# A change to a kernel

A Trainium2 kernel in raw Bass. Each change is traced through the code before it is run; then its result is given, and at the end why.

## The inputs

From the reference program:

~~~python
D_MODEL = 1024
BATCH = 1
SEQ = 1024
DEPTH = 2
DEC_BATCH = 8
DEC_SEQ = 1
PAST_LEN = 1024
PAGE_SIZE = 128
N_A_LAYERS = DEPTH // 2
N_B_LAYERS = DEPTH - N_A_LAYERS
D_RNN = D_MODEL
LRU_HEADS = 8
LRU_BLOCK = D_RNN // LRU_HEADS
LRU_CONV_W = 4
LRU_C = 8.0
N_HEADS = 16
HEAD_DIM = 64
N_KV_HEADS = 4
GROUP = N_HEADS // N_KV_HEADS
Q_WIDTH = N_HEADS * HEAD_DIM
L_CMP = 32
D_CMP = 16
CMP_HIDDEN = 128
L_SEL = 64
TOP_N = 8
WINDOW = 512
Q_BLOCK = 128
ROT_DIM = HEAD_DIM // 4
ROPE_THETA = 500000.0
N_KV_SLOTS = 4
D_FF = 3 * D_MODEL
FFN_CONV_W = 3
N_MOD = 6
EPS = 1e-6
NEG_INF = -1e30
FORCED_SCORE = 1e6
kernel_name = 'hawk_nsa_yoco_decode_step'
~~~

The reference program's inputs, by name, type and shape:

~~~text
x_prompt: float32 [1, 1024, 1024]
x_sample: float32 [8, 1, 1024]
c_prompt: float32 [1, 1024]
c_sample: float32 [8, 1024]
cache_nsa_kv: float32 [80, 128, 4, 4, 64]
page_table: int32 [8, 8]
state_nsa_win: float32 [8, 512, 2, 4, 64]
state_lru_h: float32 [1, 8, 1024]
state_lru_conv: float32 [1, 8, 3, 1024]
state_ffn_conv: float32 [2, 8, 2, 6144]
w_mod: float32 [2, 1024, 6144]
b_mod: float32 [2, 6144]
g_norm: float32 [2, 4, 1024]
w_lru_in: float32 [1, 1024, 2048]
b_lru_in: float32 [1, 2048]
w_lru_conv: float32 [1, 4, 1024]
b_lru_conv: float32 [1, 1024]
w_lru_gate: float32 [1, 2, 8, 128, 128]
b_lru_gate: float32 [1, 2, 1024]
lru_lambda: float32 [1, 1024]
w_lru_out: float32 [1, 1024, 1024]
g_kv: float32 [1024]
w_mod_kv: float32 [1024, 2048]
b_mod_kv: float32 [2048]
w_kv: float32 [1024, 1536]
pe_cmp: float32 [2, 32, 64]
w_cmp1: float32 [2, 2048, 128]
b_cmp1: float32 [2, 128]
w_cmp2: float32 [2, 128, 64]
w_nsa_qg: float32 [1, 1024, 1072]
w_nsa_out: float32 [1, 1024, 1024]
w_ffn_in: float32 [2, 1024, 6144]
w_ffn_conv: float32 [2, 3, 6144]
b_ffn_conv: float32 [2, 6144]
w_ffn_out: float32 [2, 3072, 1024]
~~~

## The kernel

This version passes the check below. Parts that the changes do not touch are left out, as marked.

~~~python
import numpy as np
import concourse.bass as bass
from concourse import mybir
F32 = mybir.dt.float32
F32R = mybir.dt.float32r
I32 = mybir.dt.int32
ALU = mybir.AluOpType
ACT = mybir.ActivationFunctionType
AXX = mybir.AxisListType.X
ds = bass.ds
P = 128
D = 1024
KT = D // P
NPR = 1024
NS = 8
TOK = NPR + NS
NCH = 3
CH = TOK // NCH
NC = 1 + NS
WIDE = TOK + NC + 3
CW = WIDE // NCH
DFF = 3 * D
FT = DFF // P
PAIRS = 4
CHUNKS = FT // PAIRS
# ... lines 26 to 52 left out
def c3(ap):
    return ap.rearrange("p (c n) -> p c n", c=NCH)
# ... lines 55 to 57 left out
def rolled(eng, first, last, body):
    body(first)
    if last - first == 2:
        body(first + 1)
    elif last - first > 2:
        with eng.Fori(first + 1, last) as i:
            body(i)
def build(nc, a, o):
# ... lines 66 to 73 left out
    REG = 4 * KT * TOK
# ... lines 75 to 79 left out
    w_hi = [sb(f"w_hi{i}", [P, 1024], F32R) for i in range(2)]
    w_lo = [sb(f"w_lo{i}", [P, 1024], F32R) for i in range(2)]
# ... lines 82 to 86 left out
    rms = sb("rms", [P, TOK])
# ... lines 88 to 119 left out
    SS = [view("s_hi", 0, [P, KT, TOK], F32R), view("s_lo", 3, [P, KT, TOK], F32R)]
# ... lines 121 to 126 left out
    O0 = view("O0", 0, [P, KT, TOK])
    G = [view("g_hi", 1, [P, PAIRS, TOK], F32R), view("g_lo", 1, [P, PAIRS, TOK], F32R, REG // 2)]
# ... lines 129 to 135 left out
    F = pack([("ua", [P, WIDE + 2], F32), ("ub", [P, WIDE + 2], F32), ("wsum", [P, 48], F32), ("bq", [P, 2], F32), ("za", [P, TOK], F32), ("zb", [P, TOK], F32),
# ... lines 137 to 175 left out
    OC = view("oc", 2, [P, KT, TOK])
# ... lines 177 to 206 left out
    PA = nc.alloc_psum_tensor("PA", [P, NCH, 512], F32).ap()
    PB = nc.alloc_psum_tensor("PB", [P, NCH, 512], F32).ap()
    PC = nc.alloc_psum_tensor("PC", [P, 512], F32).ap()
    PD = nc.alloc_psum_tensor("PD", [P, 512], F32).ap()
    PS = [PA, PB]
    S = {}
    def sem(n):
        if n not in S:
            S[n] = nc.alloc_semaphore(n)
        return S[n]
# ... lines 217 to 226 left out
    def rows_of(pe, landed, bank, cs=csil, tiles=mt, loaded="mt_in"):
# ... lines 228 to 248 left out
    def row_out(act, p, bank, rows=mr):
        act.wait_ge(sem("md_rows"), p + 1)
        after(act, sem("md_fold"), p)
        act.activation(rows, bank[:, 0:2 * P].rearrange("p (e n) -> p e n", n=P), ACT.Copy).then_inc(sem("md_ev"), 1)
    def add_bias(dve, d0, n, src, folded):
        t = d0 + FIRST
        dst = modT[:, t:t + n, :] if isinstance(d0, int) else modT[:, ds(t, n), :]
# ... lines 256 to 289 left out
    GB = [(PC[:, 0:CH], PD[:, 0:CH]), (PA[:, 0, 0:CH], PA[:, 1, 0:CH]), (PA[:, 2, 0:CH], PB[:, 0, 0:CH])]
# ... lines 291 to 293 left out
    def square(act, n, k, src):
# ... lines 295 to 297 left out
        act.activation(c3(out) if src.ndim == 3 else out, src, ACT.Square).then_inc(sem("nsq_ready"), 1)
# ... lines 299 to 303 left out
    def warm(pe, bank, products):
        for _ in range(products):
            pe.matmul(bank[:, 0:P], ident, ident, start=True, stop=True, skip_group_check=True)
    def stats(pe, n, evicted):
        warm(pe, PC, {1: 12, 3: 26, 5: 12, 7: 16}[n])
        pe.wait_ge(*evicted)
        pe.wait_ge(sem("acc_added"), 7 * (n // 2) + 7)
        acc = sq_of(n, 0)
        for c in range(KT + 1):
            t = min(c * P, TOK - P)
            mm = pe.matmul(PA[:, 0, c:c + 1], acc[:, t:t + P], ones[:, 0:1], start=True, stop=True, skip_group_check=True)
        mm.then_inc(sem("col_sums"), 1)
        pe.wait_ge(sem("rst_ready"), n // 2 + 1)
        if n < 7:
            after(pe, sem("md_add"), 9 if n == 1 else 0)
            for c in (KT, 0, 1, 2, 3, 4, 5, 6, 7):
                out = PB[:, 2, 0:P] if c == KT else PCD[c // 4][:, c % 4 * P:(c % 4 + 1) * P]
                mm = pe.transpose(out, rst[:, c:c + 1].broadcast_to([P, P]), ident)
                if c in (3, 7):
                    mm.then_inc(sem("rms_spread"), 1)
            warm(pe, PA[:, 1, :], {1: 20, 3: 20, 5: 20}[n])
        else:
            for c in range(KT + 1):
                mm = pe.transpose(PB[:, c // 4, c % 4 * P:(c % 4 + 1) * P], rst[:, c:c + 1].broadcast_to([P, P]), ident)
            mm.then_inc(sem("rms_spread"), 1)
    FFN_EV = {0: 24, 1: 72 + 12 + 9 + 8}
    FFN_DONE = {0: 24, 1: 149}
    def ffn_vec(l, name, k, f):
        return v(name, f + (l * 144 + k * 48 if name == "w_ffn_conv" else l * 48))
    def ffn_act(act, l):
        E0, D0, t0 = FFN_EV[l], FFN_DONE[l], (T_FFN0, T_FFN1)[l]
        act.wait_ge(sem("x_spill"), (64, 192)[l])
        def pair(c, p, mod):
            n = c * PAIRS + (p + FT * l)
            for b, u in enumerate(("ua", "ub")):
                if p == 0:
# ... lines 340 to 352 stand in the diff
        t0 = (T_FFN0, T_FFN1)[l]
        D0 = FFN_DONE[l]
        dve.wait_ge(sem("x_spill"), (64, 192)[l])
        taps = [vec[:, VC["w_ffn_conv"] + l * 144 + k * 48:VC["w_ffn_conv"] + l * 144 + (k + 1) * 48] for k in range(3)]
        dve.tensor_tensor(F["wsum"], taps[0], taps[1], ALU.add)
        dve.drain()
        dve.tensor_tensor(F["wsum"], F["wsum"], taps[2], ALU.add)
        dve.wait_ge(sem("st_in"), 32 + 16 * (l + 1))
        fst, fsc = F["fst"], F["fsc"]
        tmp = F["g32"][:, 0:48 * NS].rearrange("p (a b) -> p a b", b=NS)
        dve.tensor_tensor(fsc, fst[:, :, 0, :], vb("w_ffn_conv", l * 144, 48, NS), ALU.mult)
        dve.tensor_tensor(tmp, fst[:, :, 1, :], vb("w_ffn_conv", l * 144 + 48, 48, NS), ALU.mult)
        dve.drain()
        dve.tensor_tensor(fsc, fsc, tmp, ALU.add)
        dve.drain()
        dve.tensor_tensor(fsc, fsc, vb("b_ffn_conv", l * 48, 48, NS), ALU.add)
        dve.drain()
        dve.wait_ge(sem("rms_out"), (1, 3)[l])
        def column(ap, f):
            return ap[:, f:f + 1] if isinstance(f, int) else ap[:, ds(f, 1)]
        def conv(c, p, n, f):
            for b, (u, z) in enumerate(((F["ua"], F["za"]), (F["ub"], F["zb"]))):
# ... lines 375 to 382 stand in the diff
                dve.drain()
                dve.tensor_scalar(z[:, 0:NPR], u[:, 2:2 + NPR], ffn_vec(l, "w_ffn_conv", 2, f + b * FT), bq, ALU.mult, ALU.add)
                dve.tensor_tensor(u[:, 2 + NPR:2 + TOK], u[:, 2 + NPR:2 + TOK], shifts, ALU.add)
                dve.tensor_scalar(tail[:, 0:2], u[:, NPR:NPR + 2], shift, None, ALU.add)
                dve.drain()
                dve.scalar_tensor_tensor(z[:, 0:NPR], u[:, 1:1 + NPR], ffn_vec(l, "w_ffn_conv", 1, f + b * FT),
                                         z[:, 0:NPR], ALU.mult, ALU.add)
                dve.scalar_tensor_tensor(z[:, NPR:TOK], u[:, 2 + NPR:2 + TOK], ffn_vec(l, "w_ffn_conv", 2, f + b * FT),
# ... lines 391 to 398 stand in the diff
            dve.tensor_tensor(F["g32"], F["gel"], F["zb"], ALU.mult)
            dve.drain()
# ... lines 401 to 415 stand in the diff
                acc_add(dve, (3, 7)[l], KT - 1)
        def chunk(c):
            for p in range(PAIRS):
# ... lines 419 to 433 stand in the diff
            prepare(dve, 7)
        sums_out(CHUNKS - 1, "last")
        dve.drain()
    def ffn_pe(pe, tile, norm_tiles, l):
        t0 = (T_FFN0, T_FFN1)[l]
        E0, V0, D0 = FFN_EV[l], 48 * l, FFN_DONE[l]
        def products(ws, ps, acts, k, w0, first, last):
            whi, wlo = w_hi[ws], w_lo[ws]
            for n, (w, x) in enumerate(((whi, acts[0]), (whi, acts[1]), (wlo, acts[0]))):
                for c in range(NCH):
                    mm = pe.matmul(PS[ps][:, c, 0:CH], w[:, w0:w0 + P], x[:, k, c * CH:(c + 1) * CH],
                                   start=(first and n == 0), stop=(last and n == 2))
            return mm
        def up(c, p, w, ws=None):
# ... lines 448 to 468 stand in the diff
            for d in range(1 if last_chunk else 0, 4):
                pe.wait_ge(sem("w_split"), w + d + 1)
                for b in range(2):
# ... lines 472 to 478 stand in the diff
                norm_tiles(t0, D0, (1, 4)[l], E0 - 1, (2, 6)[l])
            else:
                up(0, p, t0 + 2 * p, WX[0] if p == 1 else None)
            if l == 0:
                if p == 0:
                    pe.wait_ge(sem("rms_out"), 1)
                ffn_mod(pe, 0, p)
        def chunk(c, mod):
            w = (c - 1) * 12 + (t0 + 8)
            up(c, 0, w)
            if mod:
                ffn_mod(pe, c, 0)
            down(c - 1, w + 2)
            for p in range(1, PAIRS):
                up(c, p, w + 4 + 2 * p)
                if mod:
                    ffn_mod(pe, c, p)
        for c in range(1, CHUNKS - 1):
            chunk(c, l == 0)
        if l == 0:
            fold_of(pe, 32, PD[:, 6 * NC:8 * NC])
        chunk(CHUNKS - 1, False)
        down(CHUNKS - 1, t0 + 68, True)
# ... lines 502 to 512 left out
    PCD = [PC, PD]
    def kv_act(act):
# ... lines 515 to 520 left out
        for n in range(12):
# ... lines 522 to 525 left out
            act.wait_ge(sem("tile_done"), KV_DONE + n + 1)
# ... lines 527 to 529 left out
            act.activation(c3(kb[n % 2]), PS[n % 2][:, :, 0:CW], ACT.Copy).then_inc(sem("ev_act"), 1)
# ... lines 531 to 540 left out
    def kv_pe(pe, tile, norm_tiles, first_tiles):
# ... lines 542 to 558 left out
        for n in range(2, 12):
            pe.wait_ge(sem("w_split"), T_KV + n + 1)
            pe.wait_ge(sem("ev_act"), KV_EV + n - 1)
# ... lines 562 to 571 left out
    def kv_dve(dve):
# ... lines 573 to 576 left out
        def scaled(n):
            k = kb[n % 2]
            dve.wait_ge(sem("ev_act"), KV_EV + n + 1)
# ... lines 580 to 584 left out
        def used(n):
# ... lines 586 to 592 left out
            elif n in ROT:
# ... lines 594 to 597 left out
                for c in range(3):
                    u = USE[n] + c
                    dve.wait_ge(sem("aux_done"), u + 1)
                    cs = slice(c * CH, (c + 1) * CH)
                    dve.tensor_tensor(kx[:, cs], PCD[u % 2][:, 0:CH], sinT[:, cs], ALU.mult).then_inc(sem("aux_used"), 1)
# ... lines 603 to 628 left out
        dve.wait_ge(sem("tile_done"), KV_DONE + 12)
# ... lines 630 to 642 left out
    def edge_lo(dve, shift):
        dve.tensor_tensor(HB[1][:, :, NPR:TOK], ts, HB[0][:, :, NPR:TOK].bitcast(F32), ALU.subtract)
        dve.tensor_copy(HB[1][:, :, WIDE - 3:WIDE], mrows(shift)[:, :, 0:3])
        dve.tensor_tensor(HB[1][:, :, TOK:TOK + NC], mrows(shift), HB[0][:, :, TOK:TOK + NC].bitcast(F32),
                          ALU.subtract).then_inc(sem("edge_lo"), 1)
        dve.drain()
    def lo_row(dve, hn, scale, k):
        dve.wait_ge(sem("hi_done"), 8 * hn + k + 1)
        dve.scalar_tensor_tensor(HB[1][:, k, 0:NPR], X[:, k, 0:NPR], mcol(scale, k), HB[0][:, k, 0:NPR].bitcast(F32),
                                 ALU.mult, ALU.subtract).then_inc(sem("h_ready"), 1)
    def lo_rows(dve, hn, n, scale):
        root = NB[NREG[n]][f"t0_{NREG[n]}"][:, 0:256]
        for k in range(KT):
            lo_row(dve, hn, scale, k)
            if k == 3:
                dve.wait_ge(sem("sqrt_done"), n + 1)
                dve.reciprocal(root, root)
                dve.reciprocal(rms[:, NPR:TOK], rms[:, NPR:TOK]).then_inc(sem("rms_inverted"), 1)
# ... lines 661 to 663 left out
    def q_hi(act, first, last):
        for k in range(first, last):
            if k < KT - 1:
                act.wait_ge(sem("hb_free"), k + 1)
            else:
                act.wait_ge(sem("tile_done"), KV_DONE + 12)
            hi_row(act, 7, k)
    def norm_act(act, n, x_done, scale):
# ... lines 672 to 681 left out
        act.activation(rms[:, NPR:TOK], PD[:, 0:NS], ACT.Sqrt, bias=deps).then_inc(sem("sqrt_done"), 1)
        act.wait_ge(sem("rms_spread2"), n // 2)
        act.activation(rms[:, 0:512], PC, ACT.Copy)
        act.activation(rms[:, 512:1024], PD, ACT.Copy).then_inc(sem("rms_out"), 1)
    Q_EV, Q_DONE = 84, 132
    def q_pe(pe, tile):
        for n in range(2, 9):
            pe.wait_ge(sem("w_split"), T_Q + n + 1)
            pe.wait_ge(sem("ev_act"), Q_EV + n - 1)
# ... lines 691 to 695 left out
        pe.transpose(PD[0:NS, 0:48], rms[0:48, NPR:TOK], ident[0:48, 0:48]).then_inc(sem("gt_done"), 1)
    def q_rows(n):
        return XQ[:, n * TOK:n * TOK + WIDE] if n < 8 else kx
    def q_act(act):
        act.wait_ge(sem("x_spill"), 128)
        for n in range(9):
            act.wait_ge(sem("tile_done"), Q_DONE + n + 1)
            after(act, sem("q_scaled"), n)
            act.activation(c3(q_rows(n)), PS[n % 2][:, :, 0:CW], ACT.Copy).then_inc(sem("ev_act"), 1)
        act.wait_ge(sem("q_scaled"), 9)
        act.activation(rms, kx[:, 0:TOK], ACT.Tanh, scale=0.5).then_inc(sem("gate_tanh"), 1)
    def q_dve(dve):
        for n in range(9):
            q = q_rows(n)
            dve.wait_ge(sem("ev_act"), Q_EV + n + 1)
# ... lines 711 to 733 left out
    def stage_c_pe(pe):
# ... lines 735 to 762 left out
        for u in range(16):
# ... lines 764 to 782 left out
            pe.matmul(PCD[u % 2], C["vc"][:, t, :], flat(C["ct"]), start=True, stop=True).then_inc(sem("oc_mm"), 1)
        fold_of(pe, 48, PB[:, 2, 6 * NC:8 * NC], mr2, fold2)
    def stage_c_act(act):
# ... lines 786 to 795 left out
        for u in range(16):
# ... lines 797 to 802 left out
            act.activation(flat(C["ct"]), PB[:, u % 2, :], ACT.Copy).then_inc(sem("ct_ready"), 1)
            act.wait_ge(sem("oc_mm"), u + 1)
            act.activation(OC[:, t * 4:t * 4 + 4, i * P:(i + 1) * P], PCD[u % 2].rearrange("p (r n) -> p r n", n=P),
                           ACT.Copy).then_inc(sem("oc_done"), 1)
# ... lines 807 to 820 left out
    def stage_c_dve(dve):
# ... lines 822 to 837 left out
        def shifted(u):
            i = u % QT
            ps, s3 = blocks(PA[:, u % 2, :], i), blocks(pbuf[u % 2][:, 0:512], i)
# ... lines 841 to 848 left out
            dve.tensor_tensor(s3, ps, bn(C["cm"], i), ALU.subtract).then_inc(sem("cs_ready"), 1)
# ... lines 850 to 852 left out
        for u in range(16):
# ... lines 854 to 862 left out
            dve.tensor_reduce(C["cs"], s3, AXX, ALU.add)
            dve.drain()
            if i == 0:
                dve.tensor_scalar(C["cs"], C["cs"], 1e-30, None, ALU.max)
# ... lines 867 to 869 left out
            dve.tensor_tensor(s3, s3, bn(C["cs"], i), ALU.mult).then_inc(sem("pc_done"), 1)
# ... lines 871 to 911 left out
    def pack_in(sp):
        sp.wait_ge(sem("kb_rotated"), 4)
        for dst, src in ((cosT, a["cos_packed"]), (sinT, a["sin_packed"])):
            sp.dma_start(dst, src).then_inc(sem("qpk_in"), 16)
        sp.wait_ge(sem("kc_done"), 1)
        sp.wait_ge(sem("qpk_out"), 16 * 6)
        for i, dst in enumerate((qpk, qsw)):
            sp.dma_start(dst, q_dram[i].rearrange("(t p) c -> p t c", p=P)).then_inc(sem("qpk_in"), 16)
# ... lines 920 to 1020 left out
    def att_act(act):
        def copy_out(g):
# ... lines 1023 to 1025 left out
            act.activation(to, of, ACT.Copy).then_inc(sem("pt0_ready"), 1)
            if g % 2:
                act.wait_ge(sem("t1_done"), g + 1)
                to, of = half_rows(g, 1)
                act.activation(to, of, ACT.Copy).then_inc(sem("pt_odd_ready"), 1)
# ... lines 1031 to 1044 left out
    def att_dve(dve):
        def maxima(g):
# ... lines 1047 to 1049 left out
            for half in range(2):
# ... lines 1051 to 1054 left out
                for b, k, x, n, w in runs(g, True):
                    ps, pb = PS[half][:, g % 2, n * P:(n + w) * P], ring[half][:, x * P:(x + w) * P]
                    nm = nmx[:, (2 * j + b) % 16, half:half + 1]
                    first = 3e38 if k == branch_tiles(i, b)[0] else nm
# ... lines 1059 to 1072 left out
        def add(j):
            r, t, i = BLOCKS[j]
            dve.wait_ge(sem("pv_done"), LAST_GROUP[j] + 1)
            dst = OC[:, r + 4 * t, i * P:(i + 1) * P]
            dve.tensor_tensor(dst, dst, PS[j % 2][:, 2, 0:P], ALU.add).then_inc(sem("oc_added"), 1)
# ... lines 1078 to 1123 left out
    def smp_pe(pe):
# ... lines 1125 to 1135 left out
        for s in range(NS + 1):
            if s < NS:
# ... lines 1138 to 1142 left out
                for kv in range(2):
                    for m in range(16):
                        rhs = big[:, :, kv * 256 + (m % 8) * 32:kv * 256 + (m % 8) * 32 + 32].rearrange("p j (g b) -> p j g b", b=8)
                        dst = out[kv][:, :, 1:65] if m < 8 else out[kv][:, :, 0:64]
# ... lines 1147 to 1172 left out
        pe.matmul(PC[:, 0:64], perm, s_c, start=True, stop=True).then_inc(sem("simp_mm"), 1)
# ... lines 1174 to 1207 left out
    def smp_act(act):
# ... lines 1209 to 1222 left out
        act.activation(pT[:, 4:8, :].rearrange("p k n -> p (k n)"), PA[:, 1, :], ACT.Copy).then_inc(sem("pT_half"), 1)
        for k in range(KT):
            if k == 0:
                act.wait_ge(sem("so_copied"), 1)
            act.activation(OS[1][:, k, :], OC[:, k, :], ACT.Copy).then_inc(sem("o_hi"), 1)
    def smp_dve(dve):
# ... lines 1229 to 1302 left out
        for t in range(2):
            for half in range(2):
                hs = slice(64 * half, 64 * half + 64)
                for par in range(2):
                    x0 = 48 * par + 8 * t + 4 * half
                    dst = OC[hs, 4 * t:4 * t + 4, NPR + par:TOK:2].rearrange("p r (a s) -> p a s r", a=2)
# ... lines 1309 to 1311 left out
        for k in range(KT):
            dve.wait_ge(sem("o_hi"), k + 1)
            dve.tensor_tensor(OS[0][:, k, :], OC[:, k, :], OS[1][:, k, :].bitcast(F32), ALU.subtract).then_inc(sem("o_ready"), 1)
        dve.drain()
    def smp_sp(sp):
# ... lines 1317 to 1320 left out
        for dst, n in ((sw1k, "w1k"), (sw1v, "w1v"), (sw2, "w2"), (perm, "rowsum"), (sE, "rows"), (s_hm, "head_of_row"), (s_smp, "sample_of_row")):
            sp.dma_start(flat(dst), a[n]).then_inc(sem("smp_in"), 16)
        sp.wait_ge(sem("ptab_in"), 16)
        def pages(s, src, dst, name):
            for j in range(PAGES):
                page = sp.value_load(ptab[0:1, s * PAGES + j:s * PAGES + j + 1], min_val=0, max_val=NPHYS - 1)
                sp.dma_start(dst(j), a[src][ds(page, 1)].rearrange("o p n -> (o p) n")).then_inc(sem(name), 16)
# ... lines 1328 to 1342 left out
    def _(sp):
        for dst, src in ((cT, a["cT"]), (vec, a["vec"]), (fold, a["fold"]), (ident, a["ident"])):
            sp.dma_start(dst, src).then_inc(sem("const_in"), 16)
# ... lines 1346 to 1396 left out
        def ffn_loads(l, t0, x_done, h_done):
# ... lines 1398 to 1403 left out
            sp.dma_start(F["fst"].rearrange("p a b c -> p (a b c)"), a[f"fst{l}"]).then_inc(sem("st_in"), 16)
            if l == 0:
# ... lines 1406 to 1409 left out
                def chunk(c):
                    for n in range(12):
                        tile_load((c - 1) * 12 + (t0 + 8 + n), n % 2)
                        if n in (1, 3, 9, 11):
                            mod_load(sp, c * PAIRS + (12 + (1, 3, 9, 11).index(n)))
# ... lines 1415 to 1418 left out
            sp.wait_ge(sem("g_ready"), FT * (l + 1))
            sp.wait_ge(sem("tail_ready"), 2 * FT * (l + 1))
            sp.dma_start(o[f"ffn_tail{l}"], F["utail"].rearrange("p a b -> p (a b)")).then_inc(sem("out_ffn"), 16)
# ... lines 1422 to 1427 left out
        for dst, src in ((cosT, a["cos"]), (sinT, a["sin"])):
            sp.dma_start(dst, src).then_inc(sem("rope_in"), 16)
        stream(T_KV + 6, T_KV + 8)
        sp.wait_ge(sem("tile_done"), 124)
        sp.dma_start(perm, a["perm"]).then_inc(sem("rope_in"), 16)
        stream(T_KV + 8, T_O)
        sp.wait_ge(sem("tile_done"), 141)
        for dst, n in ((C["w1k"], "w1k"), (C["w1v"], "w1v"), (C["w2"], "w2"), (C["pe"], "pe"), (C["cadd"], "cadd"),
                       (C["cmul"], "cmul"), (C["m1"], "m1"), (C["m2"], "m2"), (wmask, "wmask")):
            sp.dma_start(flat(dst), a[n]).then_inc(sem("cmp_in" if n in ("w1k", "w1v", "w2", "pe") else "att_in"), 16)
# ... lines 1438 to 1462 left out
    def _(pool):
        def split(t, b, landed, done, into=None):
            hi, lo = into or (w_hi[b], w_lo[b])
            pool.wait_ge(sem(f"w_in{b}"), landed)
            after(pool, sem("tile_done"), done)
            pool.tensor_tensor(hi, w_raw[b], zero.broadcast_to([P, 1024]), ALU.add)
            pool.drain()
            pool.tensor_tensor(lo, w_raw[b], hi.bitcast(F32), ALU.subtract).then_inc(sem("w_split"), 1)
# ... lines 1471 to 1497 left out
    def _(act):
# ... lines 1499 to 1502 left out
        def squares(n, src, ready):
# ... lines 1504 to 1511 left out
            act.activation(c3(rms), PA[:, :, 0:CH], ACT.Sqrt, bias=deps).then_inc(sem("sqrt_done"), 1)
        def root(n):
            act.wait_ge(sem("col_sums"), n // 2 + 1)
            act.activation(rst, PA[:, 0, 0:KT + 1], ACT.Sqrt, bias=deps).then_inc(sem("sqrt_done"), 1)
            if n < 7:
                for half in range(2):
                    act.wait_ge(sem("rms_spread"), n + half)
                    act.activation(rms[:, half * 512:half * 512 + 512], PCD[half], ACT.Copy).then_inc(sem("row_out"), 1)
# ... lines 1520 to 1530 left out
        for b in range(4):
            act.wait_ge(sem("mod_mm"), b + 1)
            act.activation(mrow[:, b, :], PB[:, b, :] if b < 3 else PC, ACT.Copy).then_inc(sem("mod_row"), 1)
        act.wait_ge(sem("prep_done"), 1)
        modulate(0, HA, 1, 0)
        def lru_gates(j):
            row_out(act, j, PD)
            for c in range(NCH):
# ... lines 1539 to 1542 left out
                cs = slice(c * CH, (c + 1) * CH)
# ... lines 1544 to 1554 left out
        def lru_root(j):
            after(act, sem("root_used"), j)
            act.activation(rms, L["tr"], ACT.Sqrt).then_inc(sem("root_ready"), 1)
        def lru_tail():
            j = KT - 1
            row_out(act, j, PD)
            for c in range(NCH):
# ... lines 1562 to 1564 left out
                cs = slice(c * CH, (c + 1) * CH)
                act.activation(L["tr"][:, cs], GB[c][0], ACT.Tanh, bias=v("b_lru_gate", j), scale=0.5)
                act.activation(L["ti"][:, cs], GB[c][1], ACT.Tanh, bias=v("b_lru_gate", j + 8),
# ... lines 1568 to 1571 left out
                act.activation(L["lq"][:, cs], L["tr"][:, cs], ACT.Exp, bias=sp2n[:, j:j + 1], scale=sp2n[:, j:j + 1])
                act.activation(L["tr"][:, cs], L["tr"][:, cs], ACT.Tanh, bias=sp2[:, j:j + 1], scale=sp2[:, j:j + 1])
                act.drain()
                act.activation(L["lq"][:, cs], L["lq"][:, cs], ACT.Identity, bias=lhalf, scale=0.5).then_inc(sem("t3_ready"), 1)
            act.wait_ge(sem("root_used"), j)
            for c in range(NCH):
                cs = slice(c * CH, (c + 1) * CH)
                act.activation(rms[:, cs], L["tr"][:, cs], ACT.Sqrt).then_inc(sem("root_ready"), 1)
        def lru_y(j):
            act.drain()
            act.wait_ge(sem("tile_done"), j * 2 + 1)
            act.activation(mark, deps[0:1, :], ACT.Copy)
            act.activation(c3(kslice(Y, j)), PA[:, :, 0:CH], ACT.Gelu_apprx_tanh, bias=v("b_lru_in", j)).then_inc(sem("ev_act"), 1)
        def lru_u(j):
            act.drain()
            act.wait_ge(sem("tile_done"), j * 2 + 2)
            act.activation(mark, deps[0:1, :], ACT.Copy)
            act.activation(c3(L["lu"][:, 3:3 + TOK]), PB[:, :, 0:CH], ACT.Identity,
                           bias=v("b_lru_in", j + 8)).then_inc(sem("ev_act"), 1)
# ... lines 1591 to 1601 left out
        with act.Fori(2, KT) as j:
# ... lines 1603 to 1605 left out
            lru_u(j)
        lru_tail()
        for n in range(KT):
            act.wait_ge(sem("tile_done"), 16 + n + 1)
            square(act, 1, n, PS[n % 2][:, :, 0:CH])
            act.activation(c3(O1[:, n, :]), PS[n % 2][:, :, 0:CH], ACT.Copy).then_inc(sem("ev_act"), 1)
            if n < 4:
                row_out(act, 8 + n, PC)
        root(1)
# ... lines 1615 to 1621 stand in the diff
        kv_act(act)
        q_act(act)
        stage_c_act(act)
        for n in ("kwin", "vwin", "lst", "fst0", "fst1"):
            act.dma_start(o[n], a[n]).then_inc(sem("out_copy"), 16)
        att_act(act)
        smp_act(act)
        for n in range(KT):
            act.wait_ge(sem("tile_done"), 141 + n + 1)
            square(act, 5, n, PS[(141 + n) % 2][:, :, 0:CH])
            act.activation(c3(O1[:, n, :]), PS[(141 + n) % 2][:, :, 0:CH], ACT.Copy).then_inc(sem("ev_act"), 1)
        root(5)
# ... lines 1634 to 1640 stand in the diff
    def _(pe):
        def sums(n):
            for k in range(KT):
                pe.wait_ge(sem("sq_ready"), 4 * n + k + 1)
                b = NB[NREG[n]][f"sq{k % 2}_{NREG[n]}"]
                for c in range(NCH):
                    mm = pe.matmul(PA[:, c, 0:CH], ones, b[:, c * CH:(c + 1) * CH], start=(k == 0), stop=(k == KT - 1))
                mm.then_inc(sem("sq_used"), 1)
        def tile(t, ws, ps, acts, K=KT, kw=P, off=0, h0=None, between=None, hs="h_ready", width=CH, freed=None):
            whi, wlo = (w_hi[ws], w_lo[ws]) if isinstance(ws, int) else ws
            for k in range(K):
                if h0 is not None:
                    pe.wait_ge(sem(hs), h0 + k + 1)
                w0 = k * kw + off
                for n, (w, x) in enumerate(((whi, acts[0]), (whi, acts[1]), (wlo, acts[0]))):
                    for c in range(NCH):
                        mm = pe.matmul(PS[ps][:, c, 0:width], w[:, w0:w0 + P], x[:, k, c * width:(c + 1) * width],
# ... lines 1658 to 1660 left out
                if between and k >= KT - NCH:
                    between(k - (KT - NCH))
            mm.then_inc(sem("tile_done"), 1)
# ... lines 1664 to 1666 left out
        for b in range(4):
            pe.wait_ge(sem(f"mw_in{b}"), 16)
            bank = PB[:, b, :] if b < 3 else PC
# ... lines 1670 to 1680 left out
        def norm_tiles(t, p0, hn, evicted, n):
            r = NREG[n]
            root = NB[r][f"t0_{r}"]
            for b in range(2):
                pe.wait_ge(sem("w_split"), t + b + 1)
                after(pe, sem("ev_act"), evicted + b)
            def terms(b, k, pairs, first, last):
                for i, (w, x) in enumerate(pairs):
                    for c in range(NCH):
                        mm = pe.matmul(PS[(p0 + b) % 2][:, c, 0:CW], w[(t + b) % 2][:, k * P:(k + 1) * P],
                                       x[:, k, c * CW:(c + 1) * CW], start=(first and i == 0), stop=last)
# ... lines 1692 to 1709 left out
            pe.matmul(PD[:, 0:NS], ones, rms[:, NPR:TOK], start=True, stop=True).then_inc(sem("part_sums"), 1)
# ... lines 1711 to 1716 left out
            for k, b in [(k, b) for k in range(KT - 2) for b in range(2)] + [(6, 0), (7, 0), (6, 1), (7, 1)]:
                pe.wait_ge(sem("h_ready"), 8 * hn + k + 1)
                mm = terms(b, k, ((w_hi, HB[1]),), False, k == KT - 1)
                if k == KT - 1:
                    mm.then_inc(sem("tile_done"), 1)
                if (k, b) == (3, 1):
                    spread()
        def first_tiles(t, p0, hn, evicted):
            pe.wait_ge(sem("edge_hi"), hn)
            for part in range(2):
                if part:
                    pe.wait_ge(sem("edge_lo"), hn)
                for b in range(2):
                    if part == 0:
                        pe.wait_ge(sem("w_split"), t + b + 1)
                        after(pe, sem("ev_act"), evicted + b)
                    whi, wlo = w_hi[(t + b) % 2], w_lo[(t + b) % 2]
# ... lines 1734 to 1741 left out
                    if part == 1:
                        mm.then_inc(sem("tile_done"), 1)
        def lru_mod(j):
            after(pe, sem("gate_ev"), j * 3)
            rows_of(pe, j * 16 + 16, PD)
            if not isinstance(j, int) or j > 0:
                pe.wait_ge(sem("ev_act"), j * 2 + 2)
                fold_of(pe, j, PB[:, 2, CH:CH + 2 * NC])
        def gate_chunk(j, c):
# ... lines 1751 to 1755 left out
            x = L["uc"][:, c * CH:(c + 1) * CH]
            pe.matmul(PC[:, 0:CH], L["gw"][:, 0:P], x, start=True, stop=True)
            if c == 0:
                pe.wait_ge(sem("md_ev"), j + 1)
            pe.matmul(PD[:, 0:CH], L["gw"][:, P:2 * P], x, start=True, stop=True).then_inc(sem("gate_mm"), 1)
        def lru_pair(j):
            for b in range(2):
                pe.wait_ge(sem("w_split"), j * 2 + b + 1)
                after(pe, sem("ev_act"), j * 2 + b - 1)
                if b and (not isinstance(j, int) or j > 1):
                    pe.wait_ge(sem("md_add"), j - 1)
                first = isinstance(j, int) and j == 0
                tile(None, b, b, HA, h0=0 if first and b == 0 else None,
                     between=None if first or b else lambda c: gate_chunk(j - 1, c))
        lru_pair(0)
        lru_pair(1)
        with pe.Fori(2, KT) as j:
# ... lines 1773 to 1777 left out
        pe.wait_ge(sem("ev_act"), 2 * KT)
        for c in range(NCH):
            x = L["uc"][:, c * CH:(c + 1) * CH]
# ... lines 1781 to 1786 left out
        fold_of(pe, 8, PB[:, 2, CH:CH + 2 * NC])
        def project(t0, p0, ev0, acts, n, ready):
            def pair(i):
                for b in range(2):
                    pe.wait_ge(sem("w_split"), i * 2 + t0 + b + 1)
                    after(pe, sem("ev_act"), i * 2 + ev0 + b - 1)
                    first = isinstance(i, int) and b == 0
                    tile(None, (t0 + b) % 2, (p0 + b) % 2, acts, h0=0 if first else None, hs=ready)
            rolled(pe, 0, n // 2, pair)
        for n in range(KT):
            pe.wait_ge(sem("w_split"), T_LRUO + n + 1)
            pe.wait_ge(sem("ev_act"), 16 + n - 1)
            if n == 1:
                pe.wait_ge(sem("md_add"), 8)
            tile(None, n % 2, n % 2, SS, h0=0 if n == 0 else None, hs="s_ready")
            if n < 4:
                pe.wait_ge(sem("md_ev"), 8 + n)
                rows_of(pe, 16 * (9 + n), PC)
            if 1 <= n <= 4:
# ... lines 1806 to 1812 stand in the diff
        att_pe(pe)
        smp_pe(pe)
# ... lines 1815 to 1821 stand in the diff
        dve.memset(one, 1.0).then_inc(sem("one_ready"), 1)
        dve.memset(csil[:, KT * NC:96], 0.0).then_inc(sem("csil_ready"), 1)
        dve.wait_ge(sem("const_in"), 16 * 4)
        dve.tensor_scalar(vec[:, VC["g_norm"]:VC["g_norm"] + 72], vec[:, VC["g_norm"]:VC["g_norm"] + 72],
                          32.0, None, ALU.mult)
        dve.tensor_scalar(vec[:, VC["b_lru_gate"]:VC["b_lru_gate"] + 16], vec[:, VC["b_lru_gate"]:VC["b_lru_gate"] + 16],
                          0.5, None, ALU.mult)
        lam = vec[:, VC["lam"]:VC["lam"] + 8]
        dve.tensor_scalar(ts[:, :, 1], lam, -1.0, 0.0, ALU.mult, ALU.max)
        dve.scalar_tensor_tensor(ts[:, :, 0], lam, -1.0, lam, ALU.mult, ALU.min).then_inc(sem("lru_prep"), 1)
# ... lines 1832 to 1855 left out
        def rms_of(n):
            dve.wait_ge(sem("sqrt_done"), n + 1)
            dve.reciprocal(rms, rms)
            dve.drain()
        def normed_samples(src, r=rms[:, NPR:TOK]):
            dve.tensor_tensor(ts, src[:, :, NPR:TOK], r.unsqueeze(1).broadcast_to([P, KT, NS]), ALU.mult)
            dve.drain()
        def modulate(n, src, dst, scale, shift):
# ... lines 1864 to 1878 left out
            for k in range(KT + 1):
# ... lines 1880 to 1884 left out
                if k >= 1:
                    dve.wait_ge(sem("hi_done"), k)
                    dve.tensor_tensor(dst[1][:, k - 1, 0:NPR], b[f"h{(k - 1) % 2}_{NREG[n]}"][:, 0:NPR],
                                      dst[0][:, k - 1, 0:NPR].bitcast(F32), ALU.subtract).then_inc(sem("h_ready"), 1)
            dve.drain()
        def residual(r, n, src, gate, scale=None, shift=None):
# ... lines 1891 to 1924 left out
            if scale is not None:
# ... lines 1926 to 1931 left out
                dve.tensor_reduce(rms[:, NPR:TOK], ts.rearrange("p k s -> p s k"), AXX, ALU.add).then_inc(sem("edge_lo"), 1)
# ... lines 1933 to 1969 left out
        def lru_state(j):
            q, am, hs = L["lq"], L["am"], L["hs"]
            dve.wait_ge(sem("root_ready"), j + 1)
            dve.tensor_tensor(q, q, rms, ALU.mult).then_inc(sem("root_used"), 1)
# ... lines 1974 to 1984 left out
            dve.tensor_tensor(kslice(SS[1], j), hs, kslice(SS[0], j).bitcast(F32), ALU.subtract).then_inc(sem("s_ready"), 1)
            dve.drain()
        def lru_tail():
            j = KT - 1
            tr, ti, q, am, uc, hs = (L[n] for n in ("tr", "ti", "lq", "am", "uc", "hs"))
            for c in range(NCH):
                cs = slice(c * CH, (c + 1) * CH)
# ... lines 1992 to 2001 left out
            for c in range(NCH):
                cs = slice(c * CH, (c + 1) * CH)
                ps = slice(c * CH, min((c + 1) * CH, NPR))
# ... lines 2005 to 2020 left out
                last = dve.tensor_tensor(SS[1][:, j, cs], y[:, cs], SS[0][:, j, cs].bitcast(F32), ALU.subtract)
            last.then_inc(sem("s_ready"), 1)
            dve.drain()
        pair = PB[:, 2, CH:CH + 2 * NC]
# ... lines 2025 to 2201 left out
~~~

## The check

Each version is built for the chip and then run in the instruction-level simulator with its race detector on. The run must end, and the outputs must be finite and agree with the reference within bounds. A version can fail by a data race, a semaphore race, a deadlock, NaN or inf, wrong values, a read of memory that it has not written, or a refusal by the build. The simulator fills memory that was never written with NaN and refuses most reads of bytes that still belong to an earlier tile.

## Change 1, to the kernel above

~~~diff
--- before.py
+++ after.py
@@ -340,13 +340,25 @@
                     act.wait_ge(sem("tile_done"), c * 16 + (D0 + b + 1) - 8 * (0 if isinstance(c, int) and c == 0 else 1))
                 else:
                     act.wait_ge(sem("tile_done"), c * 16 + (D0 + 2 * p + b + 1))
+                if isinstance(c, int) and c == CHUNKS - 1 and p == PAIRS - 1 and b == 1:
+                    continue
                 after(act, sem("conv_done"), n * 2 - (1 - b))
                 act.activation(c3(F[u][:, 2:2 + WIDE]), PS[(D0 + b) % 2][:, :, 0:CW], ACT.Copy).then_inc(sem("ev_act"), 1)
             if mod:
                 row_out(act, c * PAIRS + (p + 12), PC)
             act.wait_ge(sem("conv_done"), n * 2 + 1)
             act.activation(F["gel"], F["za"], ACT.Gelu_apprx_tanh).then_inc(sem("gelu_ready"), 1)
-        rolled(act, 0, CHUNKS - 1, lambda c: [pair(c, p, l == 0) for p in range(PAIRS)])
+        def first_sums():
+            for n in range(KT):
+                act.wait_ge(sem("tile_done"), D0 + 10 + n + 1)
+                act.activation(c3(O0[:, n, :]), PS[(D0 + n) % 2][:, :, 0:CH], ACT.Copy).then_inc(sem("sum_out"), 1)
+        for p in range(PAIRS):
+            pair(0, p, l == 0)
+        for p in range(PAIRS):
+            pair(1, p, l == 0)
+            if p == 0:
+                first_sums()
+        rolled(act, 2, CHUNKS - 1, lambda c: [pair(c, p, l == 0) for p in range(PAIRS)])
         for p in range(PAIRS):
             pair(CHUNKS - 1, p, False)
     def ffn_dve(dve, l):
@@ -375,8 +387,19 @@
                 shift, shifts = u[:, 2 + TOK:3 + TOK], u[:, 3 + TOK:2 + TOK + NC]
                 bq = F["bq"][:, b:b + 1]
                 tail = kslice(F["utail"], f + b * FT)
-                dve.wait_ge(sem("ev_act"), (c * 8 + (FFN_EV[l] + 2 * p + b + 1)))
-                dve.tensor_tensor(u[:, 2:2 + TOK], u[:, 2:2 + TOK], rms, ALU.mult)
+                last = isinstance(c, int) and c == CHUNKS - 1 and p == PAIRS - 1 and b == 1
+                if last:
+                    dve.wait_ge(sem("tile_done"), c * 16 + (D0 + 2 * p + b + 1))
+                    ps = PS[(D0 + b) % 2]
+                    dve.tensor_copy(u[:, 2 + TOK:2 + WIDE], ps[:, 2, TOK - 2 * CW:CW])
+                    dve.tensor_tensor(u[:, 2:2 + 2 * CW].rearrange("p (c n) -> p c n", n=CW), ps[:, 0:2, 0:CW],
+                                      rms[:, 0:2 * CW].rearrange("p (c n) -> p c n", n=CW), ALU.mult)
+                    dve.tensor_tensor(u[:, 2 + 2 * CW:2 + TOK], ps[:, 2, 0:TOK - 2 * CW], rms[:, 2 * CW:TOK],
+                                      ALU.mult).then_inc(sem("ev_act"), 1)
+                    dve.drain()
+                else:
+                    dve.wait_ge(sem("ev_act"), (c * 8 + (FFN_EV[l] + 2 * p + b + 1)))
+                    dve.tensor_tensor(u[:, 2:2 + TOK], u[:, 2:2 + TOK], rms, ALU.mult)
                 dve.tensor_scalar(u[:, 0:2], shift.broadcast_to([P, 2]), -1.0, None, ALU.mult)
                 dve.scalar_tensor_tensor(bq, shift, column(F["wsum"], f + b * FT), ffn_vec(l, "b_ffn_conv", 0, f + b * FT),
                                          ALU.mult, ALU.add)
@@ -391,8 +414,9 @@
                                          kslice(F["fsc"], f + b * FT), ALU.mult, ALU.add)
                 dve.tensor_copy(tail[:, 2:2 + NS], u[:, 2 + NPR:2 + TOK]).then_inc(sem("tail_ready"), 1)
                 dve.drain()
-                dve.scalar_tensor_tensor(z[:, 0:NPR], u[:, 0:NPR], ffn_vec(l, "w_ffn_conv", 0, f + b * FT),
-                                         z[:, 0:NPR], ALU.mult, ALU.add).then_inc(sem("conv_done"), 1)
+                if not last:
+                    dve.scalar_tensor_tensor(z[:, 0:NPR], u[:, 0:NPR], ffn_vec(l, "w_ffn_conv", 0, f + b * FT),
+                                             z[:, 0:NPR], ALU.mult, ALU.add).then_inc(sem("conv_done"), 1)
         def gated(c, p, n):
             dve.drain()
             dve.wait_ge(sem("gelu_ready"), n + 1)
@@ -401,15 +425,28 @@
             dve.tensor_copy(G[0][:, p, :], F["g32"])
             dve.drain()
             dve.tensor_tensor(G[1][:, p, :], F["g32"], G[0][:, p, :].bitcast(F32), ALU.subtract).then_inc(sem("g_ready"), 1)
+        def last_gated(p, n, f):
+            dve.wait_ge(sem("gelu_ready"), n + 1)
+            for i in range(NCH):
+                cs = slice(i * CH, (i + 1) * CH)
+                ct = slice(i * CH, min((i + 1) * CH, NPR))
+                z = dve.scalar_tensor_tensor(F["zb"][:, ct], F["ub"][:, ct], ffn_vec(l, "w_ffn_conv", 0, f + FT),
+                                             F["zb"][:, ct], ALU.mult, ALU.add)
+                if i == NCH - 1:
+                    z.then_inc(sem("conv_done"), 1)
+                dve.drain()
+                dve.tensor_tensor(F["g32"][:, cs], F["gel"][:, cs], F["zb"][:, cs], ALU.mult)
+                dve.drain()
+                dve.tensor_copy(G[0][:, p, cs], F["g32"][:, cs])
+                dve.drain()
+                dve.tensor_tensor(G[1][:, p, cs], F["g32"][:, cs], G[0][:, p, cs].bitcast(F32),
+                                  ALU.subtract).then_inc(sem("g_third" if i < NCH - 1 else "g_ready"), 1)
         def sums_out(c, first):
             for n in range(KT):
                 dve.wait_ge(sem("tile_done"), c * 16 + (D0 + 10 + n + 1 if not (first == "last") else D0 + 8 + n + 1))
                 ps = PS[(D0 + n) % 2][:, :, 0:CH]
                 dst = c3(O0[:, n, :])
-                if first is True:
-                    dve.tensor_copy(dst, ps).then_inc(sem("ev_dve"), 1)
-                else:
-                    dve.tensor_tensor(dst, dst, ps, ALU.add).then_inc(sem("ev_dve"), 1)
+                dve.tensor_tensor(dst, dst, ps, ALU.add).then_inc(sem("sum_out"), 1)
                 if first == "last" and n >= 2:
                     acc_add(dve, (3, 7)[l], n - 1)
             if first == "last":
@@ -419,15 +456,19 @@
                 n = c * PAIRS + (p + FT * l)
                 f = c * PAIRS + p
                 conv(c, p, n, f)
-                if p == 0 and not (isinstance(c, int) and c == 0):
-                    sums_out(c - 1, isinstance(c, int) and c == 1)
-                gated(c, p, n)
+                if p == 0 and not (isinstance(c, int) and c < 2):
+                    sums_out(c - 1, False)
+                if isinstance(c, int) and c == CHUNKS - 1 and p == PAIRS - 1:
+                    last_gated(p, n, f)
+                else:
+                    gated(c, p, n)
                 if p == 0 and l == 0 and not (isinstance(c, int) and c == 0):
                     add_bias(dve, c * 8 + 16, 8, PD[:, 0:8 * NC], c * PAIRS + 12)
         chunk(0)
         chunk(1)
-        with dve.Fori(2, CHUNKS) as c:
+        with dve.Fori(2, CHUNKS - 1) as c:
             chunk(c)
+        chunk(CHUNKS - 1)
         if l == 0:
             prepare(dve, 5)
             prepare(dve, 13)
@@ -448,21 +489,30 @@
             for b in range(2):
                 pe.wait_ge(sem("w_split"), w + b + 1)
                 if p == 1 and not (isinstance(c, int) and c == 0):
-                    pe.wait_ge(sem("ev_dve"), c * 8 + (V0 + b - 1))
+                    pe.wait_ge(sem("sum_out"), c * 8 + (V0 + b - 1))
                 else:
                     pe.wait_ge(sem("ev_act"), c * 8 + (E0 + 2 * p + b - 1))
                 tile(None, ws if ws and b == 0 else (t0 + b) % 2, (D0 + b) % 2, HB, width=CW)
         def down(c, w, last_chunk=False):
             if last_chunk:
                 pe.wait_ge(sem("w_split"), w + 1)
-                for ks in ((0, 1, 2), (3,)):
-                    pe.wait_ge(sem("g_ready"), c * PAIRS + (ks[-1] + 1 + FT * l))
+                pe.wait_ge(sem("g_ready"), c * PAIRS + (3 + FT * l))
+                for b in range(2):
+                    pe.wait_ge(sem("ev_act"), c * 8 + (E0 + b + 7))
+                    for k in range(3):
+                        products(t0 % 2, (D0 + b) % 2, G, k, k * 256 + b * P, k == 0, False)
+                warm(pe, PC, 10)
+                whi, wlo = w_hi[t0 % 2], w_lo[t0 % 2]
+                for i in range(NCH):
+                    if i < NCH - 1:
+                        pe.wait_ge(sem("g_third"), 2 * l + i + 1)
+                    else:
+                        pe.wait_ge(sem("g_ready"), c * PAIRS + (4 + FT * l))
                     for b in range(2):
-                        if ks[0] == 0:
-                            pe.wait_ge(sem("ev_act"), c * 8 + (E0 + b + 7))
-                        for k in ks:
-                            mm = products(t0 % 2, (D0 + b) % 2, G, k, k * 256 + b * P, k == 0, k == 3)
-                        if ks[-1] == 3:
+                        for wt, x in ((whi, G[0]), (whi, G[1]), (wlo, G[0])):
+                            mm = pe.matmul(PS[(D0 + b) % 2][:, i, 0:CH], wt[:, 3 * 256 + b * P:3 * 256 + (b + 1) * P],
+                                           x[:, 3, i * CH:(i + 1) * CH], start=False, stop=(wt is wlo))
+                        if i == NCH - 1:
                             mm.then_inc(sem("tile_done"), 1)
             else:
                 pe.wait_ge(sem("g_ready"), c * PAIRS + (PAIRS + FT * l))
@@ -472,7 +522,7 @@
                     if d == 0:
                         pe.wait_ge(sem("ev_act"), c * 8 + (E0 + b + 9))
                     else:
-                        pe.wait_ge(sem("ev_dve"), c * 8 + (V0 + 2 * d + b - 1))
+                        pe.wait_ge(sem("sum_out"), c * 8 + (V0 + 2 * d + b - 1))
                     tile(None, (t0 + d) % 2, (D0 + b) % 2, G, K=PAIRS, kw=256, off=b * P)
         for p in range(PAIRS):
             if p == 0:
@@ -1615,7 +1665,7 @@
         norm_act(act, 2, 0, 4)
         ffn_act(act, 0)
         for k in range(KT):
-            act.wait_ge(sem("ev_dve"), CHUNKS * 8 - 8 + k + 1)
+            act.wait_ge(sem("sum_out"), CHUNKS * 8 - 8 + k + 1)
             square(act, 3, k, O0[:, k, :])
         root(3)
         norm_act(act, 4, 8, 13)
@@ -1634,7 +1684,7 @@
         norm_act(act, 6, 16, 10)
         ffn_act(act, 1)
         for k in range(KT):
-            act.wait_ge(sem("ev_dve"), 48 + CHUNKS * 8 - 8 + k + 1)
+            act.wait_ge(sem("sum_out"), 48 + CHUNKS * 8 - 8 + k + 1)
             square(act, 7, k, O0[:, k, :])
         root(7)
     @block.tensor
@@ -1806,7 +1856,7 @@
                 fold_of(pe, 8 + n, PD[:, 2 * (n - 1) * NC:2 * n * NC])
         stats(pe, 1, (sem("ev_act"), 24))
         ffn_pe(pe, tile, norm_tiles, 0)
-        stats(pe, 3, (sem("ev_dve"), CHUNKS * 8))
+        stats(pe, 3, (sem("sum_out"), CHUNKS * 8))
         kv_pe(pe, tile, norm_tiles, first_tiles)
         q_pe(pe, tile)
         stage_c_pe(pe)
@@ -1815,7 +1865,7 @@
         project(T_O, 141, 93, [OS[1], OS[0]], KT, "o_ready")
         stats(pe, 5, (sem("ev_act"), 101))
         ffn_pe(pe, tile, norm_tiles, 1)
-        stats(pe, 7, (sem("ev_dve"), 48 + CHUNKS * 8))
+        stats(pe, 7, (sem("sum_out"), 48 + CHUNKS * 8))
     @block.vector
     def _(dve):
         dve.memset(deps, D * EPS)
~~~

### Trace

**1. Hunks in order.**
- `ffn_act.pair`: the `continue` skips ACT's eviction of up tile (c=5, p=3, b=1).
- `ffn_act`: `first_sums` moves chunk 0's eight down sums to ACT (PSUM PA/PB into `O0`, semaphore `sum_out`), called after `pair(1, 0)`. The rolled part starts at 2.
- `conv`: for that last tile DVE reads PSUM itself, scales by `rms`, writes `ub` and increments `ev_act`.
- `conv` end: the last tap and its `conv_done` are skipped for that tile.
- `last_gated`: the tap, product and G split run in thirds, with `g_third` and `g_ready`.
- `sums_out`: always adds, increments `sum_out`. The `first is True` copy is gone.
- `chunk`: `sums_out` is skipped for c<2. The loop is `Fori(2, CHUNKS - 1)` plus `chunk(5)`.
- `ffn_pe`: `ev_dve` becomes `sum_out`. In the last down, the k=3 products of d=0 are split by thirds, with `warm(pe, PC, 10)`.
- The waits of squares and stats are renamed.

**2. Constants.** FT=24, PAIRS=4, CHUNKS=6, TOK=1032, CH=344, WIDE=1044, CW=348. Layer 0 has D0=24, E0=24, V0=0. Layer 1 has D0=149, E0=101, V0=48.

**3. Tile counts.** Chunk 0 has 8 up tiles, and each later chunk has up(c,0) 2, down(c-1) 8, up 6. Down(0) tile n is therefore D0+10+n+1, which matches `first_sums`. Its bank is `PS[(D0 + n) % 2]`, and n=2d+b gives PE's `(D0 + b) % 2`. Up (5,3,1) is D0+80+6+1+1 = D0+88, and DVE's new wait has the same value.

**4. Can two engines' increments of `sum_out` mix?** ACT gives V0+1..V0+8, and DVE gives the rest from sums_out(1). PE's up(1,1) waits for `c * 8 + (V0 + b - 1)`, that is V0+7 and V0+8. Down(1) comes later on PE, and DVE's first sum waits for its `tile_done`. All eight ACT increments precede DVE's first. The same chain orders ACT's writes of `O0` before DVE reads them.

**5. And `ev_act`?** ACT's last increment in the layer is E0+47 (b=0). DVE waits for E0+47 in `conv` b=0 before it does b=1, then adds E0+48. ACT's next increment lies behind its `sum_out` waits for chunk 5, which DVE meets afterwards. The total stays 48 per layer, so 24+48=72 still fits `FFN_EV[1]`.

**6. Does moving the sums to ACT deadlock?** ACT in `pair(1, 0)` evicts both up tiles (E0+9, E0+10), emits the gelu, then waits for D0+11. Down(0) d=0 waits for E0+9+b and for `g_ready` 4+24l, given by gated(0,3). For d=1, b=0 it waits for V0+1, the first ACT sum. DVE's gated(1,0) needs only the gelu already issued. For l=0, `row_out` of row 16 precedes `first_sums`, and `ffn_mod(pe, 1, 0)` precedes down(0). No cycle appears. The body of `ffn_mod` is left out.

**7. What did the removed sums_out(0) hold back on DVE?** Before, chunk(1), p=0 ran conv, then sums_out(0), then gated. The sums waited for `tile_done` D0+11..D0+18, so all of down(0) had finished before gated(1,0). The new condition `c < 2` removes those waits from DVE for c=1. Waits on its path to gated(1,0):
- conv(1,0): `ev_act` E0+9 and E0+10, raised when up(1,0) has been evicted.
- gated: `dve.wait_ge(sem("gelu_ready"), n + 1)`.

Gated then runs `dve.tensor_copy(G[0][:, p, :], F["g32"])` with p=0, and later the subtract into `G[1][:, 0, :]`.

**8. Who reads those bytes?** Down(0) runs `tile(None, ..., G, K=PAIRS, kw=256, off=b * P)`, reading `x[:, k, ...]` for k=0..3 from both `G[0]` and `G[1]`. This happens in all eight tiles. G is one buffer, `view("g_hi", 1, [P, PAIRS, TOK], F32R)` with its low half, indexed by p only, so chunk 1's p=0 overwrites chunk 0's row 0.

**9. Does another edge order them?** ACT's gelu of pair(1,0) waits only for `conv_done` n*2+1. `first_sums`, which does wait for down(0), is called after that gelu. On PE, down(0) d=0 itself waits for E0+9, the event that also releases conv(1,0). `row_out`'s `md_rows` comes from `ffn_mod(1,0)`, which PE issues before down(0). Lines 399 to 400, inside gated, are a tensor_tensor and a drain, not a wait. Thus neither DVE nor anything it waits on has seen the end of down(0).

The down tiles d=1..3 also wait for ACT's sums, so most of down(0) lies after the point where DVE may start. Nothing orders the write of `G[:, 0, :]` against these matmul reads. The next gated(1,1) is safe, since conv(1,1) waits for an up(1,1) eviction, which follows down(0). Later chunks keep sums_out(c-1) before gated(c,0). The hole is chunk 1, p=0, in both layers.

**10. Direct PSUM eviction.** The copy moves `ps[:, 2, 336:348]`, 12 values, to `u[:, 1034:1046]`. The first product is 2×348 against `rms[:, 0:696]`, the second 336 against `rms[:, 696:1032]`. Each has one PSUM input and fp32 output. A drain follows before `shift` is read. PE's reuse of that bank waits for E0+48.

**11. `last_gated` and the last down.** The thirds are 0:344, 344:688 and 688:1024 for the tap; zb 1024:1032 was already written in conv. Each step has a drain. `g_third` gives 2 per layer, and PE waits for 2l+1, 2l+2, then `g_ready` 24. The PSUM groups start at k=0 and end with `wlo` on k=3, one bank per third. `warm` writes PC, whose last row_out (c=4) precedes this through gelu and `g_ready`. These places close.

**12. Forecast.** Counts, shapes and the shared semaphores hold. The fault is the lost wait in chunk 1: DVE rewrites `G[0][:, 0, :]` and `G[1][:, 0, :]` while PE's down(0) still reads them. No semaphore separates the two on any schedule, so the race detector should report it in layer 0. Wrong sums may follow from it, but the race is met first.

Verdict before the run: it fails with a data race (chance of passing: 4 in 100).

### Result

The version failed with a data race.

~~~text
RaceCondition: Single-core race (core 0)
WRITE(g_hi_86) without proper synchronization with prior op READ(g_hi_86) which is PE instruction #2866, but this WRITE is only synchronized with PE instructions through #2823.
Prior Instruction I-8750 :  PE Matmult out=[dt.float32@PB_set:[[1536, 128], [1, 344]]] in=[dt.float32r@g_hi_86_set:[[4128, 128], [1, 344]], dt.float32r@w_lo0_53_set+128:[[1024, 128], [1, 128]]] start_tensor_calc=False stop_tensor_calc=False tile_size=(128, 128) tile_position=(0, 0) 
Current Instruction I-27611 : DVE TensorCopy out=[dt.float32r@g_hi_86_set:[[4128, 128], [1, 1032]]] in=[dt.float32@g32_123_set:[[1032, 128], [1, 1032]]] 
~~~

## Trying a fix

Step 9 found it: the `DVE TensorCopy` of 1032 columns from `g32` into `g_hi_86` is chunk 1's `G[0][:, 0, :]` write. The PE read with `w_lo0_53_set+128` is down(0), b=1; DVE is synchronized only through PE #2823, short of #2866.

~~~diff
--- before.py
+++ after.py
@@ -423,4 +423,6 @@
             dve.tensor_tensor(F["g32"], F["gel"], F["zb"], ALU.mult)
             dve.drain()
+            if p == 0 and isinstance(c, int) and c == 1:
+                dve.wait_ge(sem("tile_done"), D0 + 18)
             dve.tensor_copy(G[0][:, p, :], F["g32"])
             dve.drain()
~~~

Down(0)'s eighth tile raises `tile_done` to D0+18, so both G writes now follow every read of row 0, in both layers. The sums stay on ACT. No cycle is visible: `first_sums` follows a gelu already issued, and down(0) needs nothing from gated(1,0). The remaining risk is a fault hidden behind the first, in `last_gated`, the shared `ev_act`, or a wait on `ev_dve` in a left-out line. Chance of passing: 88 in 100.

The patched version passed the check.

The pass confirms that the wait for D0+18 removes the reported race without a deadlock, and that no left-out line waits on `ev_dve` in vain; the patched version was not run on a chip. It cures the fault: all of down(0) now precedes both G writes. Given up is their overlap with down(0), while the `g32` product stays ahead. A wait in `chunk` before `gated` would hold that product too.

## Why change 1 failed

The rule comes from the Trainium skill's page "Trainium Architecture — The Big Picture": engines run in parallel, and unsynced concurrent access to the same memory is a real hazard. Before the change, `sums_out(0)` protected these lines: DVE ran it ahead of `gated(1, 0)`, so its `tile_done` waits, meant for the sums, also held back the G writes. On hardware the down(0) sums could come out wrong (not run).

The trace in hindsight. Steps 7 to 9 decided it: the removed waits, the shared G row, then the search for another edge. The reported pair is the one they name.

Step 11 has one short count: "then `g_ready` 24" holds for layer 0 only; in layer 1 the wait is 5*4+4+24=48, and DVE supplies it. Its "Each step has a drain" is also loose: no drain follows the subtract into `G[1]`, and none is needed there, since the next third touches other columns.

Steps 6 and 9 rest partly on `ffn_mod`, whose body is left out; they use that it is issued before down(0) and, in step 9, that it raises `md_rows`, which the printed code does not show. Step 12's wrong sums were not run. The patched version's pass settles that steps 4, 5, 6, 10 and 11 hide no fault that the check reports.

To carry over. When a consumer loop moves from one engine to another, list the waits it held on the old engine. Wherever a later access there touches bytes of the work that those waits covered, such as a write that reuses a single-buffered operand, check that something else still orders it after that work.
